# A change to a kernel

A Trainium2 kernel in Tile. Each change is traced through the code before it is run; then its result is given, and at the end why.

## The inputs

From the reference program:

~~~python
D_MODEL = 1024
BATCH = 1
SEQ = 1024
DEPTH = 1
N_META = 16
ATTN_WIDTH = D_MODEL // 2
SSM_WIDTH = D_MODEL - ATTN_WIDTH
N_ATTN_HEADS = 4
QK_DIM = ATTN_WIDTH // N_ATTN_HEADS // 2
V_DIM = 2 * QK_DIM
ROT_DIM = QK_DIM // 4
ROPE_THETA = 500000.0
SSM_GROUP = 16
N_SSM_GROUPS = SSM_WIDTH // SSM_GROUP
SSM_STATE = 64
D_FF = -(-8 * D_MODEL // (3 * 256)) * 256
Q_BLOCK = 128
EPS = 1e-6
QK_COLS = N_ATTN_HEADS * QK_DIM
V_COLS = N_ATTN_HEADS * V_DIM
IN_COLS = 4 * QK_COLS + V_COLS + SSM_WIDTH
_first_inputs = first_inputs
_narrow_inputs = first_inputs
D_PLE = 256
RET_HEAD_DIM = 128
RET_WIDTH = D_MODEL // 2
RET_HEADS = RET_WIDTH // RET_HEAD_DIM
RET_CHUNK = 128
RWKV_HEAD_DIM = 64
RWKV_WIDTH = D_MODEL - RET_WIDTH
RWKV_HEADS = RWKV_WIDTH // RWKV_HEAD_DIM
DECAY_LORA = 64
AAA_LORA = 64
GATE_LORA = 128
D_FF_2 = ((8 * D_MODEL + 3 * 256 - 1) // (3 * 256)) * 256
RET_COLS = 4 * RET_WIDTH
RWKV_COLS = 3 * RWKV_WIDTH + DECAY_LORA + AAA_LORA + GATE_LORA
def setup_inputs(seed=0):
    out = dict(first_inputs(seed))
    for name, value in second_inputs(seed + 1).items():
        if name != "x":
            out[name + "_2"] = value
    return out
def setup_inputs(seed=0):
    import zlib
    import numpy as np
    out = dict(_drawn_inputs(seed))
    spreads = {}
    factors = {}
    for name, (base, spread) in spreads.items():
        noise = np.random.default_rng([zlib.crc32(name.encode()), seed]).standard_normal(out[name].shape)
        drawn = base * np.exp(spread * noise) if base else spread * noise
        out[name] = __import__('jax').numpy.asarray(drawn.astype(out[name].dtype))
    for name, factor in factors.items():
        out[name] = (out[name] * factor).astype(out[name].dtype)
    return out
~~~

## The kernel

This version passes the check below. Parts that the changes do not touch are left out, as marked.

~~~python
import itertools
import math
from contextlib import ExitStack
import numpy as np
import concourse.bass as bass
import concourse.tile as tile
from concourse import mybir
F32 = mybir.dt.float32
F32R = mybir.dt.float32r
AF = mybir.ActivationFunctionType
ALU = mybir.AluOpType
AX = mybir.AxisListType
PSUM = bass.MemoryType.PSUM
DRAM = bass.MemoryType.DRAM
NT = 8
RS = [62] * 12 + [97] * 4
PJ = 14
OE = 24
NH = 14
CHN, SON, PRN, FIL = 22, 43, 26, 1.0
S5N, S5A = 300, 1000
GLN = 16
HC, HS, HP = 200, 200, 200
H5, HA, HW, HG = 0, 100, 0, 0
P1B, SCX, ATB = 1, 1, 2
STG = "st"
W2B = 1
QB, QTB, QKB, ATN = 14, 1, 1, 400
WK = 4, 2
WV = 4, 1
VKN, QLD, ATI = 350, 45, 20
SCB, TRB = 3, 1
QLP, AMA, OCE, CMP, CMT = 1, 1, 0, 3, 0
NEG = -float(2.0**100)
CDEC = math.exp(-0.5)
GAMMA = [1.0 - 2.0 ** (-5.0 - h) for h in range(4)]
class Builder:
    def __init__(self, tc, I, out):
        self.tc, self.nc, self.I, self.out = tc, tc.nc, I, out
        self.n = 0
        self.top = ExitStack()
        self.const = self.pool("const", 1)
        self.dram = self.top.enter_context(tc.tile_pool(name="dram", bufs=1, space=DRAM))
        self.S = {}
        for name, shape in SCRATCH:
            self.S[name] = self.t(self.dram, shape, tag=name)
        self.C = {}
    def pool(self, name, bufs=1, space=None, stack=None, side=None):
        kw = {"space": space} if space else {}
        if side:
            kw["side"] = side
        return (stack or self.top).enter_context(
            self.tc.tile_pool(name=name, bufs=bufs, reuse_waits="tile", **kw))
    def t(self, pool, shape, dt=F32, tag=None, bufs=None):
        self.n += 1
        kw = {"bufs": bufs} if bufs else {}
        return pool.tile(list(shape), dt, tag=tag, name=f"{tag}_{self.n}", **kw)
    def load_const(self, name, pool=None):
        src = self.I[name]
        c = self.t(pool or self.const, src.shape, tag="c_" + name)
        self.nc.sync.dma_start(c, src)
        if pool is None:
            self.C[name] = c
        return c
    def split(self, hi, lo, src, hi_eng=None):
        self.nc.scalar.activation(hi, src, AF.Copy)
        self.nc.vector.tensor_tensor(lo, src, hi, ALU.subtract)
    def wpool(self, name, units, raws, stack, side=None):
        pw = self.pool(name, units, None, stack, side)
        return pw, raws
    def wunit(self, src, ws=None):
        pw, raws = ws or self.ws
        with self.tc.high_priority(HW) if HW else ExitStack():
            raw = self.t(pw, [128, 1024], F32, "raw", raws)
            self.nc.sync.dma_start(raw, src)
            hi = self.t(pw, [128, 1024], F32R, "w")
            lo = self.t(pw, [128, 1024], F32R, "w")
            self.split(hi, lo, raw)
        return hi, lo
    def mm3(self, out, l, r, start, stop):
        mm = self.nc.tensor.matmul
        mm(out, l[0], r[0], start=start, stop=False)
        mm(out, l[0], r[1], start=False, stop=False)
        mm(out, l[1], r[0], start=False, stop=stop)
    def rsqrt(self, pool, ss, n, eps, rows=128, tag="rs"):
        nc = self.nc
        w = ss.shape[-1]
        ms = self.t(pool, [128, w], tag=tag + "m")
        r = self.t(pool, [128, w], tag=tag)
        nc.gpsimd.tensor_scalar(ms[:rows], ss[:rows], 1.0 / n, eps, ALU.mult, ALU.add)
        nc.gpsimd.tensor_tensor(r[:rows], ms[:rows], self.half[:rows, 0:w], ALU.pow)
        return r
    def norm_T(self, st, get_x, gain, hT, pstr, free=None, between=None):
        for grp in range(2):
            for _ in self.norm_half(grp, st, get_x, gain, [x[grp] for x in hT], pstr, "tr", free, grp and between):
                pass
    def norm_half(self, grp, st, get_x, gain, hT, pstr, tag, free=None, between=None):
# ... lines 98 to 121 left out
    def h_half(self):
        return [tuple(self.t(self.ph, [128, 512], F32R, "h") for _ in range(2)) for _ in range(8)]
    def new_hT(self):
        h = [self.h_half() for _ in range(2)]
        return [(h[0][k], h[1][k]) for k in range(8)]
    def ffn(self, hT, w, acc, fresh, pf, ps):
        nc = self.nc
        W, F = {}, {}
        def load(grp):
            for f in (2 * grp, 2 * grp + 1):
                W["up", f] = [self.wunit(w[f, j]) for j in range(2)]
        def up(f, n):
            pg = self.t(ps, [128, 512], tag="g", bufs=2)
            pu = self.t(ps, [128, 512], tag="u", bufs=2)
            for pp, ww in zip((pg, pu), W["up", f]):
                for k in range(8):
                    kc = slice(128 * k, 128 * k + 128)
                    self.mm3(pp, (ww[0][:, kc], ww[1][:, kc]), hT[k][n], k == 0, k == 7)
            s = self.t(pf, [128, 512], tag="s", bufs=2)
            nc.scalar.activation(s, pg, AF.Silu)
            v = self.t(pf, [128, 512], tag="v", bufs=2)
            nc.vector.tensor_tensor(v, s, pu, ALU.mult)
            fh = self.t(pf, [128, 512], F32R, "fh", 6)
            fl = self.t(pf, [128, 512], F32R, "fl", 6)
            self.split(fh, fl, v)
            F[f, n] = fh, fl
# ... lines 148 to 164 left out
        for grp in range(11):
            load(grp)
            f = 2 * grp
            if grp == 0:
                todo = [(up, f, 0), (up, f + 1, 0), (up, f, 1), (up, f + 1, 1)]
            elif grp < 10:
                todo = [(down, grp - 1, 0), (down, grp - 1, 1), (up, f, 0), (up, f, 1), (up, f + 1, 0), (up, f + 1, 1)]
            else:
                todo = [(down, 9, 0), (down, 9, 1), (up, f, 0), (up, f + 1, 0), (down, 10, 0), (up, f, 1), (up, f + 1, 1), (down, 10, 1)]
            for x in todo:
                x[0](*x[1:])
    def project_u(self, px, between):
        nc, C, I = self.nc, self.C, self.I
# ... lines 178 to 183 left out
        with ExitStack() as s2:
# ... lines 185 to 189 left out
            def u_mm(o, l, k):
                ww = w[k // 2]
                wc = slice(512 * (k % 2), 512 * (k % 2) + 512)
                self.mm3(o, l, (ww[0][:, wc], ww[1][:, wc]), k == 0, k == 7)
            for half in range(2):
                hc = slice(512 * half, 512 * half + 512)
                if half:
# ... lines 197 to 202 left out
                    gm = self.t(pp, [128, 8, 16], tag="gm")
                    nc.vector.tensor_tensor(gm, mraw, g[:, 0:8].unsqueeze(2).to_broadcast([128, 8, 16]), ALU.mult)
                    self.split(mh, ml, gm)
                    msq = self.t(pp, [128, 8, 16], tag="msq")
                    nc.scalar.activation(msq, mraw, AF.Square)
                    pu = [self.t(ps, [128, 512], tag="u", bufs=6) for t in range(4)]
                    pm = self.t(ps, [128, 512], tag="um")
                for k in range(8):
                    raw = self.t(pp, [128, 512], tag="xraw", bufs=3)
# ... lines 212 to 244 left out
                if half:
                    e = self.t(pp, [128, 512], tag="ue", bufs=2)
                    nc.scalar.activation(e[0:16], pm[0:16], AF.Copy, scale=self.mrs[0:16])
                    nc.sync.dma_start(self.S["um"], e[0:16])
                for t in range(4):
                    if half and t:
# ... lines 251 to 256 left out
    def xl(self, t, k):
        if t == 8:
            return self.mT[0][:, k], self.mT[1][:, k]
        hi, lo = self.xT[k][t // 4]
        c = slice(128 * (t % 4), 128 * (t % 4) + 128)
        return hi[:, c], lo[:, c]
    def xscale(self, t):
        return self.mrs[0:16] if t == 8 else self.xrs[t // 4][:, t % 4 : t % 4 + 1]
    def proj_tile(self, t, w, ps, out):
        rows = 16 if t == 8 else 128
        p = self.t(ps, [128, 512], tag="mm")[:, 0:256]
        for k in range(8):
            ww = w[k // 4]
            wc = slice(256 * (k % 4), 256 * (k % 4) + 256)
            self.mm3(p[0:rows], self.xl(t, k), (ww[0][:, wc], ww[1][:, wc]), k == 0, k == 7)
            yield
        out.append(p)
    def v_all(self, ps, pq):
        nc = self.nc
        for n in range(2):
            c = slice(256 * n, 256 * n + 256)
            vm = self.t(pq, [16, 256], tag="vm")
            w = [self.wunit(self.I["w_vqk"][n, j]) for j in range(2)]
            for t in list(range(NT)) + [8]:
                p = []
                yield from self.proj_tile(t, w, ps, p)
                nc.scalar.activation(vm if t == 8 else self.v[:, t, c], p[0][0:16] if t == 8 else p[0], AF.Copy, scale=self.xscale(t))
                yield
            nc.sync.dma_start(self.S["vm"][:, c], vm)
    def qk_tile(self, hp, q, t, w, ps, pq):
        nc = self.nc
        rows = 16 if t == 8 else 128
        p = []
        yield from self.proj_tile(t, w, ps, p)
        p = p[0]
        e = self.t(pq, [128, 4, 2, 64], tag="qk", bufs=2 if q else QKB)
        nc.scalar.activation(e[0:rows], p[0:rows].rearrange("p (g d) -> p g d", g=4).unsqueeze(2).to_broadcast([rows, 4, 2, 64]),
                             AF.Copy, scale=self.xscale(t))
        yield
        ev = e.rearrange("p g u d -> p (g u) d")[0:rows]
        x1, x2 = ev[:, :, 0:8], ev[:, :, 8:16]
        tab = self.C["rope"].rearrange("p (t s d) -> p t s d", t=9, s=2)[0:rows, t]
        cc = tab[:, 0].unsqueeze(1).to_broadcast([rows, 8, 8])
        ss = tab[:, 1].unsqueeze(1).to_broadcast([rows, 8, 8])
        m = [self.t(pq, [128, 8, 8], tag=f"rp{i}", bufs=1)[0:rows] for i in range(4)]
        for o, a, b in ((m[0], x1, cc), (m[1], x2, ss), (m[2], x2, cc), (m[3], x1, ss)):
# ... lines 303 to 316 left out
        else:
            c = slice(0, 16) if t == 8 else slice(16 + 128 * t, 144 + 128 * t)
            K = self.K[hp][:, :, c]
# ... lines 320 to 322 left out
    def qk_all(self, q, ps, pq):
        last = None
        for hp in range(2):
            w = [self.wunit(self.I["w_vqk"][2 + 2 * hp + 1 - q, j]) for j in range(2)]
            for t in ([] if q else [8]) + list(range(NT)):
                g = self.qk_tile(hp, q, t, w, ps, pq)
                yield from self.side(([(last, 1)] if last else []) + [(self.some(g, 10), 1)])
                last = g
        yield from last
    def score_bank(self, ps):
        self.nsc += 1
        more = self.sc_more and self.nsc % 3 == 0
        return self.t(self.sc_more if more else ps, [128, 512], tag="sc", bufs=2 if more else SCB)
    def attn_scores(self, hp, t, h, ps, pa, out):
# ... lines 337 to 343 left out
        nc.scalar.activation(qh, q, AF.Copy)
        (nc.gpsimd if QLP else nc.vector).tensor_tensor(ql, q, qh, ALU.subtract)
        yield
        P, R, S = [], [], []
# ... lines 348 to 391 left out
    def attn_values(self, i, hp, t, h, A, r0, ps, pa, st):
# ... lines 393 to 399 left out
        am = self.t(pa, [16, 128], tag="am", bufs=2)
        (nc.scalar.copy if AMA else nc.vector.tensor_copy)(am, pm[0:16, 0:128])
        yield
        vc = slice(128 * (2 * hp + h), 128 * (2 * hp + h) + 128)
# ... lines 404 to 422 left out
    def attn_close(self, hp, t, oc, ps, pa):
# ... lines 424 to 431 left out
        for h in range(2):
            (nc.gpsimd if OCE else nc.vector).tensor_scalar(oc[:, h], oc[:, h], rs[:, h : h + 1], 0.0, ALU.mult, ALU.add)
        yield
        pt = self.t(ps, [128, 4, 128], tag="tr", bufs=TRB)
# ... lines 436 to 442 left out
    def attn_all(self, ps, pa):
        order = [(hp, t, h) for hp in range(2) for t in range(NT) for h in range(2)]
        st = {}
        A = {}
        for i in range(len(order) + 4):
# ... lines 448 to 455 left out
            if i < len(order):
                A[i] = []
                hp, t, h = order[i]
                g.append((self.attn_scores(hp, t, h, ps, pa, A[i]), 9 + 4 * ((143 + 128 * t) // 512 + 1)))
            yield from self.side(g)
    def lam_consts(self):
        nc = self.nc
# ... lines 463 to 476 left out
    def phase_a(self):
        nc, I = self.nc, self.I
        A = ExitStack()
        X = ExitStack()
# ... lines 481 to 485 left out
        Z = {}
        with ExitStack() as sc:
            keep = self.pool("s5c", 1, None, sc, "right")
            with ExitStack() as s:
                self.ws = self.wpool("wA", 8, 2, s)
                tmp = self.pool("s5t", 1, None, s, "right")
                self.project_u(px, lambda: self.merge([(self.s5_params(keep, tmp, Z), 1)]))
                self.lam_consts()
            with ExitStack() as s:
# ... lines 495 to 513 left out
            self.ws = self.wpool("wQ", *WK, s)
            pq = self.pool("pq1", 1, stack=s)
            ps = self.pool("pqps1", 2, PSUM, s)
            qk = self.qk_all(1, ps, pq)
            self.merge([(self.some(qk, QLD), 1)])
            self.merge([(qk, 350), (self.upto(attn, ATI), ATN)])
        X.close()
        if SCX:
            self.sc_more = self.pool("scx", 1, PSUM, A)
        self.merge([(attn, 1)])
        A.close()
    def upto(self, gen, n):
        while self.attn_i < n and next(gen, 0) != 0:
            yield
    def cmul(self, eng, o, a, b, tmp, conj=False, eng2=None):
        t0, t1 = tmp[0:2]
        eng.tensor_tensor(t0, a[0], b[0], ALU.mult)
        eng.tensor_tensor(t1, a[1], b[1], ALU.mult)
        eng.tensor_tensor(o[0], t0, t1, ALU.add if conj else ALU.subtract)
        yield
        t0, t1 = tmp[-2:]
        (eng2 or eng).tensor_tensor(t0, a[0], b[1], ALU.mult)
        (eng2 or eng).tensor_tensor(t1, a[1], b[0], ALU.mult)
        eng.tensor_tensor(o[1], t1, t0, ALU.subtract if conj else ALU.add)
        yield
    def s5_params(self, keep, p, Z):
        nc = self.nc
        V = nc.vector
        TT = V.tensor_tensor
        prm = self.load_const("s5p", p)
        are, aim, ldt = (prm[:, 16 * i : 16 * i + 16] for i in range(3))
        N = iter(range(1000))
        def n(w=16):
            return self.t(p, [128, w], tag=f"sp{next(N)}")
        def cn(shape=(128, 16)):
            return tuple(self.t(p, shape, tag=f"sp{next(N)}") for _ in range(2))
        tmp = [self.t(p, [128, 128], tag=f"st{i}") for i in range(4)]
        def tm(shape):
            sz = int(np.prod(shape[1:]))
            out = []
            for x in tmp:
                v = x[:, 0:sz]
                if len(shape) == 3:
                    v = v.rearrange("p (a b) -> p a b", a=shape[1])
                out.append(v)
            return out
        def cm(o, a, b, shape=(128, 16), eng=None):
            yield from self.cmul(eng or V, o, a, b, tm(shape))
        dt = n(); mag = n(); ang = n(); k = n(); r = n(); ab = n()
        nc.scalar.activation(dt, ldt, AF.Exp)
# ... lines 564 to 576 left out
        E = {1: cn()}
# ... lines 578 to 582 left out
        yield
        pw = [self.t(keep, [128, 16, 9], tag=f"pw{i}") for i in range(2)]
        V.memset(pw[0][:, :, 0:1], 1.0)
        V.memset(pw[1][:, :, 0:1], 0.0)
        def P(a, b):
            return tuple(x[:, :, a:b] for x in pw)
        def bc(z, w):
            return tuple(x.unsqueeze(2).to_broadcast([128, 16, w]) if len(x.shape) == 2 else x.to_broadcast([128, 16, w]) for x in z)
        TT(pw[0][:, :, 1], mag, E[1][0], ALU.mult)
        TT(pw[1][:, :, 1], mag, E[1][1], ALU.mult)
        yield from cm(P(2, 3), P(1, 2), P(1, 2), (128, 16, 1))
        yield from cm(P(3, 5), P(1, 3), bc(P(2, 3), 2), (128, 16, 2))
        yield from cm(P(5, 9), P(1, 5), bc(P(4, 5), 4), (128, 16, 4))
        rv = [self.t(keep, [128, 16, 8], tag=f"rv{i}") for i in range(2)]
        for i in range(2):
            for j in range(8):
                V.tensor_copy(rv[i][:, :, j], pw[i][:, :, 7 - j])
        den, x1, nr = n(), n(), n()
        TT(den, are, are, ALU.mult)
        TT(x1, aim, aim, ALU.mult)
        TT(den, den, x1, ALU.add)
        V.reciprocal(den, den)
        V.tensor_scalar(nr, pw[0][:, :, 1], 1.0, None, ALU.subtract)
        f = tuple(self.t(keep, [128, 16], tag=f"f{i}") for i in range(2))
        yield from self.cmul(V, f, (nr, pw[1][:, :, 1]), (are, aim), tm((128, 16)), conj=True)
        for i in range(2):
            TT(f[i], f[i], den, ALU.mult)
# ... lines 610 to 612 left out
        TT(m8, m8, m8, ALU.mult)
        Z.update(pw=pw, rv=rv, m8=m8, f=bc(f, 16))
        yield
        G = nc.gpsimd
        for i in range(11):
            E[2 << i] = cn()
            yield from cm(E[2 << i], E[1 << i], E[1 << i])
        eb = [self.t(keep, [128, 16, 16], tag=f"eb{i}") for i in range(2)]
        ea = [self.t(keep, [128, 16, 9], tag=f"ea{i}") for i in range(2)]
        for tab, base, lv in ((eb, 8, 4), (ea, 128, 3)):
            G.memset(tab[0][:, :, 0:1], 1.0)
            G.memset(tab[1][:, :, 0:1], 0.0)
            for i in range(2):
                G.tensor_copy(tab[i][:, :, 1], E[base][i])
            for l in range(1, lv):
                w = 1 << l
                yield from cm(tuple(x[:, :, w : 2 * w] for x in tab), tuple(x[:, :, 0:w] for x in tab), bc(E[base << l], w), (128, 16, w), G)
        for i in range(2):
            G.tensor_copy(ea[i][:, :, 8], E[1024][i])
        Z.update(ea=ea, eb=eb)
    def s5_input(self, p, Z):
        V = self.nc.vector
        cs = self.t(p, [128, 2, 256], tag="cs")
        nc = self.nc
        bs = self.t(p, [128, 2, 256], tag="v")
        nc.sync.dma_start(bs, self.I["s5bc"][:, 0:2])
        nc.sync.dma_start(cs, self.I["s5bc"][:, 2:4])
        bre, bim, cre, cim = (x[:, i].rearrange("p (g h) -> p g h", g=16) for x in (bs, cs) for i in range(2))
        bb = [self.t(p, [128, 16, 16], tag=f"bb{i}") for i in range(2)]
        tmp = [self.t(p, [128, 576], tag=f"tg{i}")[:, 0:256].rearrange("p (a b) -> p a b", a=16) for i in range(2)]
        yield from self.cmul(V, bb, Z["f"], (bre, bim), tmp)
        ncim = self.t(p, [128, 16, 16], tag="ncim")
        V.tensor_scalar(ncim, cim, -1.0, 0.0, ALU.mult, ALU.add)
        Z.update(bb=bb, cre=cre, cim=cim, ncim=ncim)
    def s5_tables(self, q, Z, p, ps, D):
        nc = self.nc
        V, G, AC = nc.vector, nc.gpsimd, nc.scalar
        gs = slice(4 * q, 4 * q + 4)
        sh = [128, 4, 8, 16]
        tg = [self.t(p, [128, 576], tag=f"tg{i}") for i in range(2)]
        tv = [self.t(p, [128, 520], tag=f"td{i}")[:, 0:512].rearrange("p (g j h) -> p g j h", g=4, j=8) for i in range(2)]
        t8 = [x[:, 0:512].rearrange("p (g j h) -> p g j h", g=4, j=8) for x in tg]
        t9 = [x.rearrange("p (g j h) -> p g j h", g=4, j=9) for x in tg]
        w1 = [self.t(p, sh, tag=f"w1{i}") for i in range(2)]
        w3 = [self.t(p, sh, tag=f"w3{i}", bufs=2) for i in range(2)]
        def up(z, lo, hi):
            return tuple(x[:, gs, lo:hi].unsqueeze(3).to_broadcast(sh) for x in z)
        def hb(z):
            return tuple(x[:, gs].unsqueeze(2).to_broadcast(sh) for x in z)
        yield from self.cmul(V, w1, up(Z["rv"], 0, 8), hb(Z["bb"]), tv)
        w1f = [x.rearrange("p g j h -> p g (j h)") for x in w1]
        w1t = D["w1t"] = self.t(p, [128, 2, 4, 128], tag="w1t", bufs=W2B)
        for i in range(2):
            pt = self.t(ps, [128, 4, 128], tag=STG, bufs=1)
            for g in range(4):
                nc.tensor.transpose(pt[:, g], w1f[i][:, g], self.ident)
            AC.copy(w1t[:, i], pt)
            yield
        kt = self.t(p, [128, 8, 16], tag="kt")
        dm = self.t(p, [128, 8, 16], tag="dm")
        G.tensor_tensor(dm, Z["dsk"][:, 128 * q : 128 * q + 128].rearrange("p (g h) -> p g h", g=8),
                        Z["skipm"].unsqueeze(1).to_broadcast([128, 8, 16]), ALU.mult)
        yield
        for g2 in range(2):
            pk = self.t(ps, [128, 4, 16], tag=STG, bufs=1)
            b = slice(64 * g2, 64 * g2 + 64)
            for g in range(4):
                gg = 4 * q + g
                nc.tensor.matmul(pk[:, g], w1f[0][b, g], Z["cre"][b, gg], start=True, stop=False)
                nc.tensor.matmul(pk[:, g], w1f[1][b, g], Z["ncim"][b, gg], start=False, stop=True)
            V.tensor_tensor(kt[:, g2::2], pk, dm[:, g2::2], ALU.add)
            yield
        yield from self.cmul(G, w3, up(Z["pw"], 1, 9), hb((Z["cre"], Z["cim"])), t8)
        G.tensor_scalar(w3[1], w3[1], -1.0, 0.0, ALU.mult, ALU.add)
        D["w3f"] = [x.rearrange("p g j h -> p g (j h)") for x in w3]
        yield
        tb = [self.t(p, [128, 4, 9, 16], tag=f"tb{i}") for i in range(2)]
        s9 = [128, 4, 9, 16]
        yield from self.cmul(G, tb, tuple(x[:, gs].unsqueeze(3).to_broadcast(s9) for x in Z["ea"]),
                             tuple(x[:, gs].unsqueeze(2).to_broadcast(s9) for x in Z["eb"]), t9)
        D["T"] = tuple(x.rearrange("p g a b -> p g (a b)")[:, :, 0:130] for x in tb)
        w2 = D["w2"] = self.t(p, [128, 8, 8, 16], tag="w2", bufs=W2B)
        for half in range(2):
            pt = self.t(ps, [128, 4, 8, 16], tag=STG, bufs=1)
            for i in range(4):
                o = 16 * (7 - 4 * half - i)
                nc.tensor.matmul(pt[:, i], Z["shift"][:, o : o + 128], kt.rearrange("p g h -> p (g h)"), start=True, stop=True)
            AC.copy(w2[:, :, 4 * half : 4 * half + 4].rearrange("p g i h -> p i g h"), pt)
            yield
    def s5_main(self, q, Z, p, ps, D):
        nc = self.nc
        V, G, AC = nc.vector, nc.gpsimd, nc.scalar
        w1t, w2, w3f, T = (D[x] for x in ("w1t", "w2", "w3f", "T"))
        ub = self.t(p, [128, 8, 128], tag="io", bufs=2)
        nc.sync.dma_start(ub, self.S["u"].rearrange("(c j) e -> c j e", j=8)[:, :, 128 * q : 128 * q + 128])
        um = self.t(p, [2, 8, 128], tag="io", bufs=2)
        nc.sync.dma_start(um, self.S["um"].rearrange("(c j) e -> c j e", j=8)[:, :, 128 * q : 128 * q + 128])
        ur = ub.rearrange("c j (h g) -> c (j h) g", g=8)
        umr = um.rearrange("c j (h g) -> c (j h) g", g=8)
        u = self.t(p, [128, 8, 130], tag="u")
        for half in range(2):
            pt = self.t(ps, [128, 4, 128], tag="s")
            for g in range(4):
                nc.tensor.transpose(pt[:, g], ur[:, :, 4 * half + g], self.ident)
            AC.copy(u[:, 4 * half : 4 * half + 4, 2:130], pt)
            yield
        pt = self.t(ps, [128, 8, 2], tag="s")
        for g in range(8):
            nc.tensor.transpose(pt[:, g], umr[:, :, g], self.ident[0:2, 0:2])
        V.tensor_copy(u[:, :, 0:2], pt)
        yield
        v = self.t(p, [128, 2, 4, 130], tag="v")
        for g in range(4):
            pv = self.t(ps, [128, 2, 130], tag="s")
            for i in range(2):
                for g2 in range(2):
                    b = slice(64 * g2, 64 * g2 + 64)
                    nc.tensor.matmul(pv[b, i], w1t[:, i, g, b], u[:, 2 * g + g2], start=True, stop=True)
            AC.copy(v[:, :, g], pv)
            yield
        tv = [self.t(p, [128, 520], tag=f"td{i}").rearrange("p (g c) -> p g c", g=4) for i in range(4 if CMT else 2)]
        vr = self.t(p, [128, 2, 4, 130], tag="vr")
        yield from self.cmul(V, (vr[:, 0], vr[:, 1]), (v[:, 0], v[:, 1]), T, tv, conj=True, eng2=G if CMP & 1 else None)
        for i in range(2):
            for g in range(4):
                V.tensor_tensor_scan(v[:, i, g], Z["m8"][:, 4 * q + g : 4 * q + g + 1].to_broadcast([128, 130]), vr[:, i, g], 0.0, ALU.mult, ALU.add)
                yield
        yield from self.cmul(V, (vr[:, 0], vr[:, 1]), (v[:, 0], v[:, 1]), T, tv, eng2=G if CMP & 2 else None)
        ya = self.t(p, [128, 8, 8, 16], tag="io", bufs=2)
        for g2 in range(2):
            pt = self.t(ps, [128, 4, 8, 16], tag="s")
            b = slice(64 * g2, 64 * g2 + 64)
            for g in range(4):
                o = pt[:, g].rearrange("p i h -> p (i h)")
                nc.tensor.matmul(o, u[:, 2 * g + g2, 2:130], w2[:, 2 * g + g2].rearrange("p i h -> p (i h)"), start=True, stop=False)
                nc.tensor.matmul(o, vr[b, 0, g, 1:129], w3f[0][b, g], start=False, stop=False)
                nc.tensor.matmul(o, vr[b, 1, g, 1:129], w3f[1][b, g], start=False, stop=True)
            AC.copy(ya[:, :, g2::2].rearrange("p i g h -> p g i h"), pt)
            yield
        y = self.t(p, [128, 1024], tag="io", bufs=2)
        yv = y.rearrange("p (c i) -> p i c", i=8)
        for half in range(2):
            pt = self.t(ps, [128, 4, 128], tag="s")
            for i in range(4):
                nc.tensor.transpose(pt[:, i], ya[:, 4 * half + i].rearrange("p g h -> p (g h)"), self.ident)
            AC.copy(yv[:, 4 * half : 4 * half + 4], pt)
            yield
        nc.sync.dma_start(self.S["yT"][q], y)
    def s5_all(self, Z, p, ps):
        for c in ("dsk", "skipm", "shift"):
            Z[c] = self.load_const(c, p)
        yield from self.s5_input(p, Z)
        D = [{} for _ in range(4)]
        yield from self.s5_tables(0, Z, p, ps, D[0])
        for q in range(4):
            g = [(self.s5_main(q, Z, p, ps, D[q]), 73)]
            if q < 3:
                g.append((self.s5_tables(q + 1, Z, p, ps, D[q + 1]), 42))
            yield from self.side(g)
    def h_quad(self):
        return [tuple(self.t(self.ph, [128, 512], F32R, "h") for _ in range(2)) for _ in range(4)]
    def cat_quad(self, th, ct, p):
        for k in range(4):
            raw = self.t(p, [128, 512], tag="craw", bufs=2)
            self.nc.sync.dma_start(raw, self.S["cT"][k, :, 512 * th : 512 * th + 512])
            self.split(*ct[k], raw)
# ... lines 779 to 834 left out
        nc, I = self.nc, self.I
# ... lines 836 to 910 left out
    def proj_cols(self, w, hT, hf, ps):
        p = self.t(ps, [128, 512], tag="mm")
        for k in range(8):
            kc = slice(128 * k, 128 * k + 128)
            self.mm3(p, (w[0][:, kc], w[1][:, kc]), hT[k][hf], k == 0, k == 7)
        return p
    def shift(self, p, pool, i, hf, out):
        nc = self.nc
        t1 = self.t(pool, [128, 513], tag="t1", bufs=1)
        nc.scalar.activation(t1[:, 1:513], p, AF.Copy, scale=self.rwc[:, i : i + 1])
        if hf == 0:
            nc.gpsimd.memset(t1[:, 0:1], 0.0)
            nc.scalar.copy(self.carry[:, i : i + 1], t1[:, 512:513])
        else:
            nc.scalar.copy(t1[:, 0:1], self.carry[:, i : i + 1])
        nc.vector.scalar_tensor_tensor(out, p, self.omu[:, i : i + 1], t1[:, 0:512], ALU.mult, ALU.add)
    def phase_lora(self, hT, pc):
        nc, I = self.nc, self.I
        with ExitStack() as s:
# ... lines 930 to 939 left out
            for hf in range(2):
                c = slice(512 * hf, 512 * hf + 512)
                for i in range(2):
                    pp = self.proj_cols(w[i], hT, hf, ps)
                    x = self.t(p, [128, 512], tag="lx", bufs=2)
                    self.shift(pp, p, i, hf, x)
                    if i == 0:
                        nc.scalar.activation(x[0:64], x[0:64], AF.Tanh)
# ... lines 948 to 961 left out
    def rw_proj(self, pr, hT, pk, pt, ps):
        out = self.rkv[pr] = {}
        ws = {}
        for i, n in enumerate("rkv"):
            ws[n] = self.wunit(self.I["w_rw"][2 + 3 * pr + i])
            for hf in range(2):
                x = self.t(pk, [128, 512], tag=n)
                pp = self.t(ps, [128, 512], tag="mm", bufs=2)
                for k in range(8):
                    kc = slice(128 * k, 128 * k + 128)
                    self.mm3(pp, (ws[n][0][:, kc], ws[n][1][:, kc]), hT[k][hf], k == 0, k == 7)
                    yield
                self.shift(pp, pt, 2 + 3 * pr + i, hf, x)
                out[n, hf] = x
                yield
    def rw_pre(self, n, p, ps, B, D):
        nc = self.nc
        V, G, AC, TE = nc.vector, nc.gpsimd, nc.scalar, nc.tensor
# ... lines 980 to 984 left out
        def vec(n):
            return self.rwc[:, 14 + 4 * n + pr : 15 + 4 * n + pr]
        kkw, kaw, rkw = vec(2), vec(3), vec(4)
        def tmp(tag, bufs=1):
            return self.t(p, [128, 256], tag=tag, bufs=bufs)
        def ch(x):
            return x.rearrange("p (c t) -> p c t", c=4)
        a, s = tmp("a", 2), tmp("s", 2)
        for m, x in ((0, s), (1, a)):
            nc.sync.dma_start(x, self.S["lr"][m, pr, :, c0])
        cs, P, Pi = tmp("cs"), tmp("P"), tmp("Pi")
        V.tensor_tensor_scan(cs, B["reset"], s, 0.0, ALU.mult, ALU.add)
        yield
# ... lines 998 to 1002 left out
        yield
        u = tmp("u", 2)
        AC.activation(u, k, AF.Square, scale=kkw)
        pd = self.t(ps, [128, 256], tag="r0", bufs=2)
        TE.matmul(pd, self.C["bones"], u, start=True, stop=True)
        yield
        d = tmp("d")
        V.tensor_scalar(d, pd, 1e-24, None, ALU.max)
        V.reciprocal(d, d)
        yield
        AR = D["AR"] = self.t(p, [128, 4, 2, 64], tag="AR", bufs=3)
# ... lines 1014 to 1021 left out
        KB = self.t(p, [128, 4, 2, 64], tag="KB", bufs=2)
        V.scalar_tensor_tensor(d, k, kkw, a, ALU.mult, ALU.mult)
        yield
        for h in range(2):
            q = slice(64 * h, 64 * h + 64)
            V.tensor_tensor(KB[q, :, 1 - h], ch(d)[q], ch(Pi)[q], ALU.mult)
            yield
        u = tmp("u", 2)
        V.tensor_scalar(u, a, kaw, self.oka[:, pr : pr + 1], ALU.mult, ALU.add)
        yield
# ... lines 1032 to 1037 left out
        AA = D["AA"] = self.t(p, [128, 2, 4, 2, 64], tag="AA", bufs=3)
        for h in range(2):
# ... lines 1040 to 1044 left out
            yield
            V.tensor_tensor(AA[:, h], pa, B["mask"].unsqueeze(1).to_broadcast([128, 4, 2, 64]), ALU.mult)
            yield
        ds = self.t(self.dram, [4, 2, 4, 16, 16], tag="ds", bufs=2)
# ... lines 1049 to 1052 left out
        A = D["A"] = self.t(p, [128, 256], tag="As", bufs=2)
# ... lines 1054 to 1070 left out
        VU = D["VU"] = self.t(p, [128, 4, 2, 64], tag="VU", bufs=3)
# ... lines 1072 to 1081 left out
    def rw_solve(self, n, p, ps, B, D):
        nc = self.nc
        V, G, AC, TE = nc.vector, nc.gpsimd, nc.scalar, nc.tensor
        T = self.t(p, [128, 4, 16], tag="Tt", bufs=2)
# ... lines 1086 to 1098 left out
        H = [slice(0, 64), slice(64, 128)]
        s4 = [128, 4, 4, 16]
        def mat(tag):
            return self.t(p, [128, 4, 64], tag=tag)
        def v4(x):
            return x.rearrange("p c (b i) -> p c b i", b=4)
        def per(f):
            px = self.t(ps, [128, 4, 64], tag="r0", bufs=2)
            for c in range(4):
                for h in range(2):
                    f(px[H[h], c], h, c)
            return px
        bd, ob = (B["blk"][:, i].unsqueeze(1).unsqueeze(3).to_broadcast(s4) for i in range(2))
        M = mat("M")
# ... lines 1113 to 1121 left out
        E = mat("E")
        V.tensor_tensor(v4(E), v4(px), ob, ALU.mult)
        yield
        W = M
        for i in range(3):
            px = per(lambda o, h, c: TE.matmul(o, E[H[h], c], W[H[h], c], start=True, stop=True))
            yield
            W = self.t(p, [128, 4, 64], tag="TT", bufs=2) if i == 2 else mat(f"W{i}")
# ... lines 1130 to 1132 left out
    def rw_chain(self, n, p, ps, B, D):
        nc = self.nc
        V, G, AC, TE = nc.vector, nc.gpsimd, nc.scalar, nc.tensor
        pr, qt = n // 4, n % 4
        c0 = slice(256 * qt, 256 * qt + 256)
        H = [slice(0, 64), slice(64, 128)]
        AR, AA, KBt, TT, VU, pc = (D[x] for x in ("AR", "AA", "KBt", "TT", "VU", "pc"))
        lnw, lnb = (self.rwc[:, 14 + 4 * m + pr : 15 + 4 * m + pr] for m in (5, 6))
        def ch(x):
            return x.rearrange("p (c t) -> p c t", c=4)
        if qt == 0:
            self.rwS = None
        py = self.t(ps, [128, 4, 64], tag="ry", bufs=1)
        for c in range(4):
            S = self.rwS
# ... lines 1148 to 1152 left out
            X = self.t(p, [128, 64], tag="X", bufs=2)
# ... lines 1154 to 1207 left out
    def ret_proj(self, t, w, hT, ps, out):
        tk = slice(128 * (t % 4), 128 * (t % 4) + 128)
        pp = self.t(ps, [128, 512], tag="mm", bufs=2)[:, 0:256]
        for k in range(8):
            ww = w[k // 4]
            wc = slice(256 * (k % 4), 256 * (k % 4) + 256)
            self.mm3(pp, [x[:, tk] for x in hT[k][t // 4]], (ww[0][:, wc], ww[1][:, wc]), k == 0, k == 7)
            yield
        out.append(pp)
    def ret_qk(self, h, t, w, hT, p, ps, out):
        nc = self.nc
        pp = []
        yield from self.ret_proj(t, w, hT, ps, pp)
        e = self.t(p, [128, 2, 2, 64], tag="re", bufs=2)
        nc.scalar.activation(e[:, 0].rearrange("p a b -> p (a b)"), pp[0][:, 0:128], AF.Copy, scale=self.C2["rsc"][:, h : h + 1])
        nc.scalar.copy(e[:, 1].rearrange("p a b -> p (a b)"), pp[0][:, 128:256])
        out[t] = e
        yield
    def ret_tile(self, h, t, e, vg, mask, p, ps):
        nc = self.nc
        V, G, AC, TE = nc.vector, nc.gpsimd, nc.scalar, nc.tensor
        tk = slice(128 * t, 128 * t + 128)
        v, gt = vg[:, t, 0], vg[:, t, 1]
        tb = self.t(p, [128, 2, 64], tag="rtb", bufs=1)
# ... lines 1232 to 1252 left out
        st = self.t(p, [128, 128], tag="rs_t", bufs=1)
        V.tensor_tensor(st, pS, mask, ALU.mult)
        yield
        R = self.retR
# ... lines 1257 to 1270 left out
        TE.matmul(po, st, v, start=True, stop=t == 0)
# ... lines 1272 to 1286 left out
        py = self.t(ps, [128, 512], tag="rt", bufs=2)[:, 0:128]
# ... lines 1288 to 1290 left out
        AC.activation(o, py, AF.Copy, scale=self.C["gcol"][:, 41 + h : 42 + h])
# ... lines 1292 to 1294 left out
        nc, I = self.nc, self.I
# ... lines 1296 to 1315 left out
    def o_load(self, th, ct, ks, p):
        for k in ks:
            raw = self.t(p, [128, 512], tag="r")
            self.nc.sync.dma_start(raw, self.S["cT"][k, :, 512 * th : 512 * th + 512])
            self.split(*ct[k], raw)
            yield
    def o_half(self, th, ct, pw, raws, p, ps, tags, acc):
        nc = self.nc
        for nh in range(2):
# ... lines 1325 to 1341 left out
    def phase_mixers(self, hT):
        with ExitStack() as s:
# ... lines 1344 to 1346 left out
            B = {}
# ... lines 1348 to 1352 left out
            D = [{} for _ in range(16)]
            def step(i, *more):
                gens = []
                if 0 <= i - 2 < 16:
                    gens.append((self.ahead(self.rw_chain(i - 2, p, ps, B, D[i - 2]), HC), CHN))
                if 0 <= i - 1 < 16:
                    gens.append((self.ahead(self.rw_solve(i - 1, p, ps, B, D[i - 1]), HS), SON))
                if i < 16:
                    gens.append((self.ahead(self.rw_pre(i, p, ps, B, D[i]), HP), PRN))
                self.merge(gens + [(self.some(g, n), n * FIL) for g, n in more])
# ... lines 1363 to 1390 left out
    def acc_half(self, side=None):
        n = len(self.acc)
        p = self.pool(f"acc{n}", 1, None, None, side)
        self.acc += [self.t(p, [128, 1024], tag=f"acc{n + t}") for t in range(4)]
    def ahead(self, gen, n):
        while True:
            with self.tc.high_priority(n):
                if next(gen, 0) == 0:
                    return
            yield
    @staticmethod
    def some(gen, n):
        for _ in range(n):
            if next(gen, 0) == 0:
                return
            yield
    @staticmethod
    def side(gens):
        live = [[0.0, g, n] for g, n in gens]
        while live:
            x = min(live, key=lambda e: e[0])
            if next(x[1], 0) == 0:
                live.remove(x)
            x[0] += 1.0 / x[2]
            yield
    def merge(self, gens):
        for _ in self.side(gens):
            pass
    def embed_up(self, p, ps):
        nc, I = self.nc, self.I
# ... lines 1421 to 1432 left out
    def phase_o(self, ct, hT, pst):
        with ExitStack() as s:
            p = self.pool("op", 1, None, s)
            pw = self.pool("ow", 8, None, s)
            ps = self.pool("opps", 1, PSUM, s)
            self.merge([(self.o_load(1, ct, (7,), p), 1)])
            def norm(th):
                return self.norm_half(th, self.pn, lambda t: self.acc[t], self.C["gcol"][:, 24:32], [x[th] for x in hT], pst, "tr")
            self.merge([(self.o_half(1, ct, pw, [("raw", 5)], p, ps, [("o", 4)] * 4, self.acc[4:]), 72), (norm(0), NH)])
            self.merge([(norm(1), 1)])
    def phase_ffn2(self, hT, pst):
        nc, I = self.nc, self.I
# ... lines 1445 to 1479 left out
    def setup(self):
        nc = self.nc
        self.load_const("gcol")
        self.half = self.t(self.const, [128, 16], tag="half")
        nc.gpsimd.memset(self.half, -0.5)
        self.ones = self.t(self.const, [128, 1], tag="ones")
        nc.gpsimd.memset(self.ones, 1.0)
# ... lines 1487 to 1506 left out
SCRATCH = [("u", (1024, 512)), ("um", (16, 512)), ("vm", (16, 512)), ("yT", (4, 128, 1024)), ("h1", (8, 128, 1024)),
           ("h2", (8, 128, 1024)), ("cT", (8, 128, 1024)), ("pu", (8, 128, 1024)), ("lr", (3, 4, 128, 1024))]
def layout(inputs):
    f = {k: np.asarray(v) for k, v in inputs.items()}
    A = np.ascontiguousarray
    d = {}
    def cols(v, n):
        return v.reshape(n, 128).T
# ... lines 1515 to 1535 left out
    def nhalf(w):
        r = w.reshape(4, 2, 128, 2, 512).transpose(3, 0, 2, 1, 4)
        return A(r.reshape(2, 4, 128, 1024))
# ... lines 1539 to 1545 left out
    tiles = [range(1536, 1664), range(1664, 1792)]
# ... lines 1547 to 1564 left out
    def gp(v):
        return v.reshape(16, 2, 64, -1).transpose(1, 2, 0, 3).reshape(128, -1)
# ... lines 1567 to 1575 left out
def tables():
    F = np.float32
    t = {}
    I = np.eye(128, dtype=F)
# ... lines 1580 to 1614 left out
def kernel(**inputs):
# ... lines 1616 to 1620 left out
    for name, a in arrays.items():
        args[name] = nc.dram_tensor(name, a.shape, mybir.dt.from_np(a.dtype), kind="ExternalInput").ap()
    out = nc.dram_tensor("out", (1024, 1024), F32, kind="ExternalOutput").ap()
# ... lines 1624 to 1628 left out
~~~

## The check

Each version is built for the chip and then run in the instruction-level simulator with its race detector on. The run must end, and the outputs must be finite and agree with the reference within bounds. A version can fail by a data race, a semaphore race, a deadlock, NaN or inf, wrong values, a read of memory that it has not written, or a refusal by the build. The simulator fills memory that was never written with NaN and refuses most reads of bytes that still belong to an earlier tile. Tile gives a tile its slot at its first write; tiles of one tag take their slots in the order in which the code first writes them, while other ready work may be reordered; a deadlock over slots is found when the kernel is built.

## Change 1, to the kernel above

~~~diff
--- before.py
+++ after.py
@@ -30,7 +30,7 @@
 WV = 4, 1
 VKN, QLD, ATI = 350, 45, 20
 SCB, TRB = 3, 1
-QLP, AMA, OCE, CMP, CMT = 1, 1, 0, 3, 0
+QLP, AMA, OCE, CMP, CMT = 1, 1, 0, 0, 0
 NEG = -float(2.0**100)
 CDEC = math.exp(-0.5)
 GAMMA = [1.0 - 2.0 ** (-5.0 - h) for h in range(4)]
@@ -639,7 +639,7 @@
         nc.sync.dma_start(cs, self.I["s5bc"][:, 2:4])
         bre, bim, cre, cim = (x[:, i].rearrange("p (g h) -> p g h", g=16) for x in (bs, cs) for i in range(2))
         bb = [self.t(p, [128, 16, 16], tag=f"bb{i}") for i in range(2)]
-        tmp = [self.t(p, [128, 576], tag=f"tg{i}")[:, 0:256].rearrange("p (a b) -> p a b", a=16) for i in range(2)]
+        tmp = [self.t(p, [128, 576], tag=f"td{i}")[:, 0:256].rearrange("p (a b) -> p a b", a=16) for i in range(2)]
         yield from self.cmul(V, bb, Z["f"], (bre, bim), tmp)
         ncim = self.t(p, [128, 16, 16], tag="ncim")
         V.tensor_scalar(ncim, cim, -1.0, 0.0, ALU.mult, ALU.add)
@@ -649,8 +649,7 @@
         V, G, AC = nc.vector, nc.gpsimd, nc.scalar
         gs = slice(4 * q, 4 * q + 4)
         sh = [128, 4, 8, 16]
-        tg = [self.t(p, [128, 576], tag=f"tg{i}") for i in range(2)]
-        tv = [self.t(p, [128, 520], tag=f"td{i}")[:, 0:512].rearrange("p (g j h) -> p g j h", g=4, j=8) for i in range(2)]
+        tg = [self.t(p, [128, 576], tag=f"td{i}") for i in range(2)]
         t8 = [x[:, 0:512].rearrange("p (g j h) -> p g j h", g=4, j=8) for x in tg]
         t9 = [x.rearrange("p (g j h) -> p g j h", g=4, j=9) for x in tg]
         w1 = [self.t(p, sh, tag=f"w1{i}") for i in range(2)]
@@ -659,7 +658,7 @@
             return tuple(x[:, gs, lo:hi].unsqueeze(3).to_broadcast(sh) for x in z)
         def hb(z):
             return tuple(x[:, gs].unsqueeze(2).to_broadcast(sh) for x in z)
-        yield from self.cmul(V, w1, up(Z["rv"], 0, 8), hb(Z["bb"]), tv)
+        yield from self.cmul(V, w1, up(Z["rv"], 0, 8), hb(Z["bb"]), t8)
         w1f = [x.rearrange("p g j h -> p g (j h)") for x in w1]
         w1t = D["w1t"] = self.t(p, [128, 2, 4, 128], tag="w1t", bufs=W2B)
         for i in range(2):
@@ -682,13 +681,13 @@
                 nc.tensor.matmul(pk[:, g], w1f[1][b, g], Z["ncim"][b, gg], start=False, stop=True)
             V.tensor_tensor(kt[:, g2::2], pk, dm[:, g2::2], ALU.add)
             yield
-        yield from self.cmul(G, w3, up(Z["pw"], 1, 9), hb((Z["cre"], Z["cim"])), t8)
-        G.tensor_scalar(w3[1], w3[1], -1.0, 0.0, ALU.mult, ALU.add)
+        yield from self.cmul(V, w3, up(Z["pw"], 1, 9), hb((Z["cre"], Z["cim"])), t8)
+        V.tensor_scalar(w3[1], w3[1], -1.0, 0.0, ALU.mult, ALU.add)
         D["w3f"] = [x.rearrange("p g j h -> p g (j h)") for x in w3]
         yield
         tb = [self.t(p, [128, 4, 9, 16], tag=f"tb{i}") for i in range(2)]
         s9 = [128, 4, 9, 16]
-        yield from self.cmul(G, tb, tuple(x[:, gs].unsqueeze(3).to_broadcast(s9) for x in Z["ea"]),
+        yield from self.cmul(V, tb, tuple(x[:, gs].unsqueeze(3).to_broadcast(s9) for x in Z["ea"]),
                              tuple(x[:, gs].unsqueeze(2).to_broadcast(s9) for x in Z["eb"]), t9)
         D["T"] = tuple(x.rearrange("p g a b -> p g (a b)")[:, :, 0:130] for x in tb)
         w2 = D["w2"] = self.t(p, [128, 8, 8, 16], tag="w2", bufs=W2B)
@@ -705,11 +704,11 @@
         w1t, w2, w3f, T = (D[x] for x in ("w1t", "w2", "w3f", "T"))
         ub = self.t(p, [128, 8, 128], tag="io", bufs=2)
         nc.sync.dma_start(ub, self.S["u"].rearrange("(c j) e -> c j e", j=8)[:, :, 128 * q : 128 * q + 128])
-        um = self.t(p, [2, 8, 128], tag="io", bufs=2)
+        um = self.t(p, [2, 8, 128], tag="v")
         nc.sync.dma_start(um, self.S["um"].rearrange("(c j) e -> c j e", j=8)[:, :, 128 * q : 128 * q + 128])
         ur = ub.rearrange("c j (h g) -> c (j h) g", g=8)
         umr = um.rearrange("c j (h g) -> c (j h) g", g=8)
-        u = self.t(p, [128, 8, 130], tag="u")
+        u = self.t(p, [128, 8, 130], tag="u", bufs=2)
         for half in range(2):
             pt = self.t(ps, [128, 4, 128], tag="s")
             for g in range(4):
@@ -730,7 +729,7 @@
                     nc.tensor.matmul(pv[b, i], w1t[:, i, g, b], u[:, 2 * g + g2], start=True, stop=True)
             AC.copy(v[:, :, g], pv)
             yield
-        tv = [self.t(p, [128, 520], tag=f"td{i}").rearrange("p (g c) -> p g c", g=4) for i in range(4 if CMT else 2)]
+        tv = [self.t(p, [128, 576], tag=f"td{i}")[:, 0:520].rearrange("p (g c) -> p g c", g=4) for i in range(2)]
         vr = self.t(p, [128, 2, 4, 130], tag="vr")
         yield from self.cmul(V, (vr[:, 0], vr[:, 1]), (v[:, 0], v[:, 1]), T, tv, conj=True, eng2=G if CMP & 1 else None)
         for i in range(2):
~~~

### Trace

1. Hunks, in order.
 - `CMP` goes from 3 to 0, so both `eng2=G if CMP & ...` arguments in `s5_main` become None.
 - `s5_input`: `tmp` moves from tags `tg0`/`tg1` to `td0`/`td1`, still [128, 576].
 - `s5_tables`: `tg` now has tags `td0`/`td1`, and the separate `tv` pair of 520 columns is gone.
 - `s5_tables`: the `w1` cmul uses `t8` as its temporaries.
 - `s5_tables`: the `w3` cmul, the negation of `w3[1]` and the `tb` cmul move from GpSimd to Vector.
 - `s5_main`: `um` moves from tag `io` (bufs 2) to tag `v`. `u` gets bufs=2.
 - `s5_main`: `tv` is [128, 576] with tags `td0`/`td1`, sliced to 520 columns.

2. Engine legality. Multiply, add, subtract and `tensor_scalar` on SBUF fp32 operands are already issued on `V` throughout this code, for instance `yield from self.cmul(V, w1, ...)` with the same kind of broadcast views. `w3`, `tb`, `pw`, `ea` and `eb` are SBUF tiles. With `eng2=None`, `(eng2 or eng)` falls back to Vector. The arithmetic is the same, so moving the engine alone changes no value.

3. Space in the `s5` pool, in bytes per partition. Removed: `tg0` and `tg1`, 2 × 576 × 4 = 4608. Added: `td` grows from 520 to 576 columns, 2 × 56 × 4 = 448, and a second `u` slot takes 8 × 130 × 4 = 4160. The net is 448 + 4160 − 4608 = 0 before padding. `um` under tag `v` needs 1024 columns against 1040 for `v` itself, so the maximum of that tag holds. The pool keeps its size.

4. Is `um` under tag `v` safe? The order of first writes is `bs` (512 columns, `s5_input`), then `um` by DMA, then `v` by `AC.copy(v[:, :, g], pv)`. `um` is last read by the transposes `umr[:, :, g]`, issued before the first `pv`. Nothing those transposes need depends on `v`: they write `pt`, which is copied to `u[:, :, 0:2]`. `um` of quarter q+1 waits for `v` of quarter q, whose last reader is the second cmul of `s5_main(q)`, and `s5_main(q)` is emitted wholly before `s5_main(q+1)`. This place closes.

5. `u` with two slots and `io` with one user fewer (`ub`, `ya`, `y`): `ub` is last read by the transposes into `u`, before `ya` is written. `ya` is read by the transposes that feed `y`, and two slots hold both. No wait runs backwards here.

6. How many slots do `td0` and `td1` have? No `bufs` is given at any of the three sites, so the pool's default applies. The line that opens this pool is in the left-out part of `phase_a`. The printed lines still indicate it: in the same pool `w3` and `io` ask for `bufs=2` explicitly, `w1t` and `w2` ask for `bufs=W2B` with `W2B = 1`, and the change itself writes `bufs=2` to get a second `u`. The default is then read as 1.

7. The sequence of `td0` tiles. `s5_input` writes one and finishes. `s5_tables(0)` writes one (A0), uses it through the `tb` cmul, and finishes before the loop. In the trip q=0, `side` runs `s5_main(0)` at weight 73 and `s5_tables(1)` at weight 42. Both start at 0.0; `min` takes main first, for the `u` half 0. Then main stands at 1/73 and tables at 0.0, so tables takes its first step: `cmul(V, w1, ..., t8)` writes `td0` and `td1`. Call this pair A1. Its first write is emitted in the second step of the trip.

8. When does main write its `tv`? Main yields twice for the `u` halves, once for the meta columns and four times for `v`: seven yields. Its eighth step holds `eng.tensor_tensor(t0, a[0], b[0], ALU.mult)` into `tv`, call it B0. That step is picked at 7/73 = 0.096, when tables has taken about five of its fourteen steps (4/42 = 0.095). So B0 is first written after A1 in code order, and takes the slot after A1.

9. When is A1 released? After its last access. Tables' yields: 1 and 2 the `w1` cmul, 3 and 4 `w1t`, 5 `dm`, 6 and 7 `kt`, 8 and 9 the `w3` cmul, 10 the negation, 11 and 12 the `tb` cmul through `t9`, 13 and 14 `w2`. `t8` and `t9` are views of the same `tg`, so A1 stays live until the last line of step 12, `eng.tensor_tensor(o[1], t1, t0, ...)`, which writes `tb[1]`. B0 must wait for that instruction.

10. Can A1's remaining work run ahead of B0, as other ready work may be reordered? The steps up to 10 are checked first. `w1t` of quarter 1 needs the `pv` matmuls of main(0), which come before B0. `w3` has two slots. `kt`, `dm` and `w1` belong to tables alone. All these can proceed with B0 blocked.

11. Steps 11 and 12. `tb = [self.t(p, [128, 4, 9, 16], tag=f"tb{i}") ...]` also has the default single slot. The holder is `tb` of quarter 0, seen as `D["T"]`. It is read in main(0) by both `cmul(V, (vr[:, 0], vr[:, 1]), (...), T, tv, ...)` calls. So the first write of the new `tb[0]`, in step 11, waits until both of these cmuls are done with `T`.

12. Both cmuls of main(0) write their products into `tv`, which is B0. The chain: main(0)'s cmul needs B0's slot; B0 needs A1 released; A1's last access is in the `tb` cmul of tables(1); that cmul writes `tb` and needs the old `tb` released; the old `tb` is released only after main(0)'s cmuls. That is a closed cycle.

13. Did the earlier version hold this cycle? There, `t9` lived in `tg0`/`tg1`, while `td0`/`td1` served the `w1` cmul only, done at tables' step 2. B0 then waited for an instruction free of `tb`. A1's `tg` could wait on `tb` without holding main's temporaries. The merge of tags adds exactly the missing edge.

14. Could the interleave avoid it? The emission of `tb` against the second cmul does not matter: the new `tb` waits for `T` wherever it is issued. Only the first-write order of A1 and B0 matters, and that is fixed by steps 7 and 8. Engine choice does not help either, since the cycle is over slots.

15. Weighing. Space, operands, `um` and `u` close. The slot cycle between `td` and `tb` in the trip q=0 stands on every schedule, given single slots, and would be found while the kernel is built, before any value is computed. The remaining doubt is the unprinted pool line of step 6. The forecast is a deadlock over slots.

Verdict before the run: it deadlocks (chance of passing: 4 in 100).

### Result

The version deadlocked.

~~~text
DeadlockException: Deadlock detected!
Tile v_267_1327 (needed by I-1328, InstDMACopy from kernel.py::708) is waiting for a slot of tag 'v' of pool 's5' (bufs=1); all of that tag's slots are held by v_235_1055.
Tile td0_246_1119 (needed by I-1122, InstTensorTensor from kernel.py::530) is waiting for a slot of tag 'td0' of pool 's5' (bufs=1); all of that tag's slots are held by td0_227_1012.
Tile td1_247_1120 (needed by I-1123, InstTensorTensor from kernel.py::531) is waiting for a slot of tag 'td1' of pool 's5' (bufs=1); all of that tag's slots are held by td1_228_1013.
Tile tb0_253_1221 (needed by I-1225, InstTensorTensor from kernel.py::532) is waiting for a slot of tag 'tb0' of pool 's5' (bufs=1); all of that tag's slots are held by tb0_217_966.
Tile dm_338_1779 (needed by I-1780, InstTensorTensor from kernel.py::672) is waiting for a slot of tag 'dm' of pool 's5' (bufs=1); all of that tag's slots are held by dm_288_1438.
Tile s_258_1258 (needed by I-1259, InstMatmult from kernel.py::746) is waiting for a slot of tag 's' of pool 's5ps' (bufs=1); all of that tag's slots are held by s_256_1234.
Tile w2_259_1278 (needed by I-1284, InstTensorCopy from kernel.py::699) is waiting for a slot of tag 'w2' of pool 's5' (bufs=1); all of that tag's slots are held by w2_219_980.
Tile st_264_1307 (needed by I-1308, InstMatmult from kernel.py::698) is waiting for a slot of tag 'st' of pool 's5ps' (bufs=1); all of that tag's slots are held by st_260_1279.
Tile mm_541_3066 (needed by I-3067, InstMatmult from kernel.py::82) is waiting for a slot of tag 'mm' of pool 'pqps1' (bufs=2); all of that tag's slots are held by mm_527_2985, mm_533_3022.
Tile w_771_3772 (needed by I-3774, InstActivation from kernel.py::66) is waiting for a slot of tag 'w' of pool 'wQ' (bufs=4); all of that tag's slots are held by w_522_2975, w_523_2976, w_525_2981, w_526_2982.
If the tiles on a line above must be live at the same time, raise bufs= for their tag or give some of them another tag.
[cut]
~~~

## Trying a fix

Step 12 found it: `td0_246_1119` waits for `td0_227_1012`, whose last use writes `tb0_253_1221`, held off by `tb0_217_966`. A repair must end the first pair after `w3`; a fresh `td` pair for the `tb` cmul does so without more space.

~~~diff
--- before.py
+++ after.py
@@ -652,5 +652,4 @@
         tg = [self.t(p, [128, 576], tag=f"td{i}") for i in range(2)]
         t8 = [x[:, 0:512].rearrange("p (g j h) -> p g j h", g=4, j=8) for x in tg]
-        t9 = [x.rearrange("p (g j h) -> p g j h", g=4, j=9) for x in tg]
         w1 = [self.t(p, sh, tag=f"w1{i}") for i in range(2)]
         w3 = [self.t(p, sh, tag=f"w3{i}", bufs=2) for i in range(2)]
@@ -687,4 +686,6 @@
         yield
         tb = [self.t(p, [128, 4, 9, 16], tag=f"tb{i}") for i in range(2)]
+        tg = [self.t(p, [128, 576], tag=f"td{i}") for i in range(2)]
+        t9 = [x.rearrange("p (g j h) -> p g j h", g=4, j=9) for x in tg]
         s9 = [128, 4, 9, 16]
         yield from self.cmul(V, tb, tuple(x[:, gs].unsqueeze(3).to_broadcast(s9) for x in Z["ea"]),
~~~

The first pair now ends with the `w3` cmul, which needs no old `tb`. The main part's `tv` is first written at 7/73, the new pair at 10/42, so the order is first pair, `tv`, new pair. Tags, sizes and slot counts are unchanged. The risk is that the new pair depends on this interleave, or that a wait in a left-out part of `phase_a` was hidden; both look small. Chance of passing: 88 in 100.

The patched version passed the check.

The run confirms that a second `td` pair, written after main's `tv`, removes the deadlock; it was not run on a chip. The patch cures the fault and keeps the whole change. It gives up early products of the `tb` cmul and rests on the weights 73 and 42. "whose last use writes `tb0_253_1221`" is false: that use writes `tb[1]`. "must end the first pair" is too strong: by count, a second `tb` slot would also break the cycle, if the pool has room for it; that was not run.

## Why change 1 failed

A tile keeps its slot until its last access. Where that access waits for a slot of a second tag, and that slot is freed only by a reader that still needs the first slot, no order of the ready work helps. The rule comes from the message and the code. Before the change, `t9` sat in `tg0`/`tg1`, so main's `tv` waited for its slot only on the `w1` cmul, although `tb` had one slot then too.

On a chip. The build stops while the instructions are being ordered, so no program exists and nothing reaches a chip.

The trace in hindsight. Step 12 decided it, on the order set in steps 7 and 8 and the `tb` slot of step 11.

Step 13 is false in "`td0`/`td1` served the `w1` cmul only": those tags also held main's `tv` of 520 columns. What they did not hold was `t8` and `t9`, which both lay in `tg0`/`tg1`.

Recounted: 448 + 4160 = 4608, seven main yields before `tv`, fourteen tables steps, five of them picked before 7/73. In the patched version the new pair comes at 10/42 = 0.238, well after 7/73 = 0.096.

Step 6 inferred the pool default from the printed `bufs` arguments, as the line that opens the pool is left out; the message settles it with `bufs=1`. Steps 4 and 5 on `um` and `u` hold: the patched version keeps both and passes.

To carry over. When scratch tags of two interleaved generators are merged, follow each shared tile to its last access, and check whether that access waits for a slot or a value that the other generator frees or makes only after it gets the scratch.
